# A change to a kernel

A Trainium2 kernel in Tile. Each change is traced through the code before it is run; then its result is given, and at the end why.

## The inputs

From the reference program:

~~~python
D_MODEL = 1024
BATCH = 1
SEQ = 256
DEPTH = 2
CHUNK = 64
D_A = 512
CONV_A_WIDTH = 31
D_B = 512
POOL_WINDOWS = (2, 4, 8, 16)
POOL_GROUPS = len(POOL_WINDOWS)
POOL_GROUP_DIM = D_B // POOL_GROUPS
D_MIX_EVEN = D_A + D_B
IN_EVEN = 2 * D_A + D_B
D_C = 512
CONV_C_WIDTH = 3
D_D = 512
SGU_BLOCK = 128
SGU_HEADS = 4
SGU_HEAD_DIM = D_D // SGU_HEADS
D_MIX_ODD = D_C + D_D
IN_ODD = 3 * D_C + 2 * D_D
D_FF_DENSE = 2816
N_EXPERTS = 8
TOP_K = 2
D_FF_EXPERT = 3584
ALPHA = (2 * DEPTH) ** 0.25
BETA = (8 * DEPTH) ** -0.25
LN_EPS = 1e-5
N_EVEN = (DEPTH + 1) // 2
N_ODD = DEPTH // 2
kernel_name = "hybrid_conv_pool_shortconv_sgu_moe_deepnorm"
~~~

The reference program's inputs, by name, type and shape:

~~~text
x: float32 [1, 256, 1024]
even_w_in: float32 [1, 1024, 1536]
even_conv_a_w: float32 [1, 31, 512]
even_conv_a_b: float32 [1, 512]
even_norm_a_g: float32 [1, 512]
even_norm_a_b: float32 [1, 512]
even_pool_w: float32 [1, 4, 128, 128]
even_pool_scale: float32 [1, 512]
even_w_out: float32 [1, 1024, 1024]
even_ln1_g: float32 [1, 1024]
even_ln1_b: float32 [1, 1024]
even_ffn_w_gate: float32 [1, 1024, 2816]
even_ffn_w_up: float32 [1, 1024, 2816]
even_ffn_w_down: float32 [1, 2816, 1024]
even_ln2_g: float32 [1, 1024]
even_ln2_b: float32 [1, 1024]
odd_w_in: float32 [1, 1024, 2560]
odd_conv_c_w: float32 [1, 3, 512]
odd_sgu_norm_g: float32 [1, 512]
odd_sgu_norm_b: float32 [1, 512]
odd_sgu_w: float32 [1, 4, 128, 128]
odd_sgu_b: float32 [1, 4, 128]
odd_w_out: float32 [1, 1024, 1024]
odd_ln1_g: float32 [1, 1024]
odd_ln1_b: float32 [1, 1024]
odd_router: float32 [1, 1024, 8]
odd_moe_w_gate: float32 [1, 8, 1024, 3584]
odd_moe_w_up: float32 [1, 8, 1024, 3584]
odd_moe_w_down: float32 [1, 8, 3584, 1024]
odd_ln2_g: float32 [1, 1024]
odd_ln2_b: float32 [1, 1024]
~~~

## The kernel

This version passes the check below. Parts that the changes do not touch are left out, as marked.

~~~python
from collections import deque
from contextlib import ExitStack
import concourse.bass as bass
import concourse.tile as tile
from concourse import mybir
from concourse._compat import with_exitstack
F32 = mybir.dt.float32
F32R = mybir.dt.float32r
I32 = mybir.dt.int32
U32 = mybir.dt.uint32
AF = mybir.ActivationFunctionType
OP = mybir.AluOpType
AX = mybir.AxisListType
PSUM = bass.MemoryType.PSUM
P = 128
T = 256
D = 1024
DB = D // P
FF = 2816
FE = 3584
NE = 8
ALPHA = 4.0 ** 0.25
EPS = 1e-5
WIN_TAPS = 31
E_TAPS = 6
LNS = ("even_ln1", "even_ln2", "odd_ln1")
RSQRT_SEED = 0x5F3759DF
HI_BUFS, LO_BUFS = 6, 5
LOOK_HI, LOOK_LO = 4, 3
RAW_BUFS = 8
WAIT = (6, 12, 6, 2)
CARRY = {(1, 0): 1, (1, 1): 2, (0, 0): 3, (0, 1): 3}
IF_AT = 5
CARRY_AT = 1
LAST_CUT = 2
AHEAD = {"ft": (0, 50), "fd": (15, 24), "fa": (2, 18), "fc": (3, 48), "fe": (7, 50), "fb": (8, 56), "f0": (9, 18), "f1": (10, 60)}
IN_HI, IN_LO = (16, 17, 18, -7, -6, -5), (19, 20, -4, -3)
TAIL, TAIL_HI, TAIL_LO = 12, 2, 1
RANK_AT = 3
FILL = (5, 2, 5, 4)
PUMPS = (9, 9, 10, 6, 10)
PLAIN_B, PLAIN_Y = 0, 1
HOLD_EARLY, HOLD_FF = 1, 9
CUT_FF, CUT_GATE = 3, 6
FIRST_CUT = 1
WARM = (6, 0, 0)
FAST1, HI1, LO1 = True, 5, 4
ZL = (1, 3)
TURN_AT = (6, 6)
CAPS = (64, 160, 128, 128, 64, 64, 64, 64)
STARTS = ((0, 0), (2, 4), (6, 7), (1, 11), (4, 11), (5, 14), (3, 18), (7, 21))
class Halves:
    def __init__(self, tiles):
        self.tiles = tiles
    def __getitem__(self, at):
        p, k, f = at
        if isinstance(k, int):
            return self.tiles[k // 4][p, k % 4, f]
        q = k.start // 4
        return self.tiles[q][p, k.start - 4 * q:k.stop - 4 * q, f]
@with_exitstack
def tile_trunk(ctx: ExitStack, tc: tile.TileContext, a: dict, out: bass.AP, caps=CAPS, starts=STARTS,
               stop=None, dump=None):
    nc = tc.nc
    te, ve, se, pe_, sy = nc.tensor, nc.vector, nc.scalar, nc.gpsimd, nc.sync
    ctx.enter_context(tc.manual_schedule())
    consts = ctx.enter_context(tc.tile_pool(name="consts", bufs=1))
    rawp = ctx.enter_context(tc.tile_pool(name="rawp", bufs=RAW_BUFS))
    hip = ctx.enter_context(tc.tile_pool(name="hip", bufs=HI_BUFS))
    lop = ctx.enter_context(tc.tile_pool(name="lop", bufs=LO_BUFS))
    tok = ctx.enter_context(tc.tile_pool(name="tok", bufs=1))
    small = ctx.enter_context(tc.tile_pool(name="small", bufs=4))
    early = ExitStack()
    fx = ctx.enter_context(tc.tile_pool(name="fx", bufs=1, side="right"))
    big = early.enter_context(tc.tile_pool(name="big", bufs=1))
    lnp = early.enter_context(tc.tile_pool(name="lnp", bufs=1))
    psum = ctx.enter_context(tc.tile_pool(name="psum", bufs=4, space=PSUM))
    def bank(tag="mm"):
        return psum.tile([P, 512], F32, name=tag, tag=tag)
    def mm(o, lhsT, rhs, start, stop):
        te.matmul(o, lhsT, rhs, start=start, stop=stop)
    chunks, slot_pools = [], {"ra": rawp}
    raws, his, los, ahead = {}, {}, {}, {}
    state = {"use": 0}
    def cols_chunk(w, c0):
        chunks.append((lambda: w[:, c0:c0 + 256].rearrange("(k p) f -> p k f", p=P), DB, 256))
    def rows_chunk(w, r0):
        chunks.append((lambda: w[r0:r0 + 256, :].rearrange("(k p) f -> p k f", p=P), 2, D))
    def block_chunk(w, r0, c0):
        chunks.append((lambda: w[r0:r0 + 512, c0:c0 + 512].rearrange("(k p) f -> p k f", p=P), 4, 512))
    def raw_half(n):
        c, h = divmod(n, 2)
        src, k, f = chunks[c]
        if c in ahead and ahead[c] in ("whi", "wlo"):
            if c not in raws:
                pool = hip if ahead[c] == "whi" else lop
                raws[c] = [pool.tile([P, k // 2, f], F32, name=ahead[c]) for _ in range(2)]
                for i, r in enumerate(raws[c]):
                    sy.dma_start(r, src()[:, i * k // 2:(i + 1) * k // 2, :])
            return raws[c][h]
        if c not in raws:
            tag = ahead.get(c, "raw")
            raws[c] = slot_pools[tag[:2]].tile([P, k, f], F32, name="raw", tag=tag)
            v = src()
            if c < FIRST_CUT:
                for i in range(2):
                    sy.dma_start(raws[c][:, :, i * P:(i + 1) * P], v[:, :, i * P:(i + 1) * P])
            elif c < len(chunks) - LAST_CUT:
                sy.dma_start(raws[c], v)
            else:
                for i in range(2):
                    sy.dma_start(raws[c][:, i * k // 2:(i + 1) * k // 2, :], v[:, i * k // 2:(i + 1) * k // 2, :])
        return raws[c][:, :, h * P:(h + 1) * P] if k == DB else raws[c][:, h * k // 2:(h + 1) * k // 2, :]
    spare = []
    made = {"hi": 0, "lo": 0}
    plain = set()
    def prep(hi_to, lo_to):
        hi_to, lo_to = (min(v, 2 * len(chunks) - 1) for v in (hi_to, lo_to))
        while made["hi"] <= hi_to:
            n = made["hi"]
            made["hi"] += 1
            r = raw_half(n)
            if n not in his and n not in plain:
                his[n] = hip.tile(list(r.shape), F32R, name="whi")
                se.activation(his[n], r, AF.Copy)
        while made["lo"] <= lo_to:
            n = made["lo"]
            made["lo"] += 1
            if n not in los and n not in plain:
                r = raw_half(n)
                los[n] = lop.tile(list(r.shape), F32R, name="wlo")
                ve.tensor_tensor(los[n], r, his[n].bitcast(F32), op=OP.subtract)
    def spare_half():
        if not spare:
            two = rawp.tile([P, 2, D], F32R, name="held", tag="raw")
            spare.extend((two[:, 0, :], two[:, 1, :]))
        return spare.pop(0)
    def hold(n):
        r = raw_half(n)
        for d in (his, los):
            if n not in d:
                d[n] = spare_half().rearrange("p (k f) -> p k f", k=r.shape[1])
                if d is his:
                    se.activation(his[n], r, AF.Copy)
                else:
                    ve.tensor_tensor(los[n], r, his[n].bitcast(F32), op=OP.subtract)
    def use(count=1):
        n = state["use"]
        state["use"] = n + count
        if count == 1:
            end = n > 2 * len(chunks) - TAIL
            prep(n + (TAIL_HI if end else LOOK_HI), n + (TAIL_LO if end else LOOK_LO))
            return his.get(n), los.get(n)
        prep(n + count, n + count - 1)
        return [(his[m], los[m]) for m in range(n, n + count)]
    def use_plain():
        n = state["use"]
        state["use"] = n + 1
        prep(n + LOOK_HI, n + LOOK_LO)
        return raw_half(n)
    w_in, w_out = a["even_w_in"][0], a["even_w_out"][0]
    fg, fu, fd = a["even_ffn_w_gate"][0], a["even_ffn_w_up"][0], a["even_ffn_w_down"][0]
    o_in, o_out = a["odd_w_in"][0], a["odd_w_out"][0]
    mg, mu, md = a["odd_moe_w_gate"][0], a["odd_moe_w_up"][0], a["odd_moe_w_down"][0]
    eid_reg = {}
    for c0 in (512, 0, 768, 256):
        cols_chunk(w_in, c0)
    for r0 in (0, 512):
        plain.update(2 * len(chunks) + i for i in range(2 * PLAIN_B))
        block_chunk(w_in, r0, 1024)
    for r0 in (512, 768, 0, 256):
        plain.update(2 * len(chunks) + i for i in range(2 * PLAIN_Y * (r0 >= 512)))
        rows_chunk(w_out, r0)
    NFP = FF // 256
    for i in range(NFP):
        cols_chunk(fg, i * 256)
        cols_chunk(fu, i * 256)
        if 0 < i < NFP - 1:
            rows_chunk(fd, (i - 1) * 256)
    for i in (NFP - 2, NFP - 1):
        rows_chunk(fd, i * 256)
    n_odd = 2 * len(chunks)
    for r0 in (0, 512):
        block_chunk(o_in, r0, 2048)
    for c0 in (1536, 1792, 1024, 1280, 512, 768, 0, 256):
        cols_chunk(o_in, c0)
    for r0 in (512, 768, 0, 256):
        rows_chunk(o_out, r0)
    n_moe = 2 * len(chunks)
    NFB = FE // 512
    held_by = {"raw": [-1] * 8}
    held_by.update({tag: [-2] for tag in AHEAD})
    for c in range(max(c1 for _, c1 in AHEAD.values())):
        if c in IN_HI + IN_LO:
            continue
        tag = min((v[0], t) for t, v in held_by.items() if t == "raw" or AHEAD[t][0] <= c < AHEAD[t][1])[1]
        held_by[tag] = held_by[tag][1:] + [c]
        if tag != "raw":
            ahead[n_moe // 2 + c] = tag
    passes = [[(p, n - n0) for p, n0 in starts if 0 <= n - n0 < NFB] for n in range(max(n0 for _, n0 in starts) + NFB)]
    plan = []
    for n, g in enumerate(passes):
        gate = [("g", p, f) for p, f in g]
        up = [("u", p, f) for p, f in g]
        dn = [("d", p, f) for p, f in passes[n - 1]] if n else []
        plan += gate + (dn + up if len(g) > 1 else up + dn)
    plan += [("d", p, f) for p, f in passes[-1]]
    last = starts[-1][0]
    spills, kept = {}, []
    for p, n0 in starts:
        kept = [(m, k) for m, k in kept if m + NFB > n0]
        spills[p] = []
        for _, n in _blocks(caps[p]):
            k = 2 if n == P else 1
            spills[p].append(sum(v for _, v in kept) + k > 4)
            if not spills[p][-1]:
                kept.append((n0, k))
    if len(passes[-1]) == 1 and caps[last] < P:
        plan.insert(len(plan) - 2, plan.pop(len(plan) - 5))
    def expert(p, w, r0, nr, c0, ncol):
        def src():
            if p and p not in eid_reg:
                eid_reg[p] = sy.value_load(ctli[0:1, p:p + 1], min_val=0, max_val=NE - 1)
            if p == 0:
                v = w[0, r0:r0 + nr, c0:c0 + ncol]
            else:
                v = w[bass.ds(eid_reg[p], 1), r0:r0 + nr, c0:c0 + ncol].rearrange("o r f -> (o r) f")
            return v.rearrange("(k p) f -> p k f", p=P)
        chunks.append((src, nr // P, ncol))
    for what, p, f in plan:
        for h in range(2):
            if not any(n == P for _, n in _blocks(caps[p])):
                plain.update((2 * len(chunks), 2 * len(chunks) + 1))
            if what == "d":
                expert(p, md, f * 512 + h * 256, 256, 0, D)
            else:
                expert(p, mg if what == "g" else mu, h * 512, 512, f * 512, 512)
    for tag, cs in (("whi", IN_HI), ("wlo", IN_LO)):
        for c in cs:
            ahead[c + (n_moe // 2 if c > 0 else len(chunks))] = tag
    def stay_warm(n, w, m=None):
        m = w[:, 0:512] if m is None else m
        b = bank("acc") if n else None
        for _ in range(n):
            mm(b[:, :m.shape[1]], w[:, 0:P], m, True, True)
    ev = ctx.enter_context(ExitStack())
    evp = ev.enter_context(tc.tile_pool(name="evp", bufs=1))
    lrow = evp.tile([48, P], F32, name="lrow")
    names = ("even_conv_a_b", "even_norm_a_g", "even_norm_a_b", "even_pool_scale")
    crow = evp.tile([124, P], F32, name="crow")
    vrow = evp.tile([28, P], F32, name="vrow")
    warm = consts.tile([P, 1], F32)
# ... lines 253 to 255 left out
    X = tok.tile([P, 2, D], F32, name="tok")
    for t in range(2):
        sy.dma_start(X[:, t, :], x_in[t * P:(t + 1) * P, :])
    ones = consts.tile([P, P], F32)
    ve.memset(ones, 1.0)
    ident = consts.tile([P, P], F32)
# ... lines 262 to 265 left out
    upper = consts.tile([P, P], F32)
    pe_.affine_select(upper, ones, pattern=[[1, P]], compare_op=OP.is_gt, fill=0.0, base=0,
                      channel_multiplier=-1)
    def bcast(src, n):
        return bass.AP(tensor=src.tensor, offset=src.offset, ap=[[0, P], [1, n]])
    def row_bcast(pool, src, n, name, tag=None):
        t = pool.tile([P, n], F32, name=name, tag=tag or name)
        pe_.dma_start(t, bcast(src, n))
        return t
    vecs = lnp.tile([P, 28], F32, name="vecs")
    convw = evp.tile([P, 124], F32, name="convw")
    lnv = consts.tile([P, 48], F32, name="lnv")
    def vec(n, j):
        i = 4 * names.index(n) + j
        return vecs[:, i:i + 1]
    def load_vecs():
        b = bank()
        te.transpose(b[:, 0:28], vrow, ident[:28, :28])
        te.transpose(b[:, 128:252], crow, ident[:124, :124])
        se.activation(vecs, b[:, 0:28], AF.Copy)
        se.activation(convw, b[:, 128:252], AF.Copy)
    def load_gains():
        b = bank("acc")
        te.transpose(b[:, 0:48], lrow, ident[:48, :48])
        se.activation(lnv, b[:, 0:48], AF.Copy)
    def split_T(src, dst, t):
        for q in range(2):
            b = bank()
            for k in range(4):
                te.transpose(b[:, k * P:(k + 1) * P], src[:, (4 * q + k) * P:(4 * q + k + 1) * P], ident)
            b3 = b.rearrange("p (k f) -> p k f", k=4)
            split(dst[:, 4 * q:4 * q + 4, t * P:(t + 1) * P], dst[:, 4 * q:4 * q + 4, T + t * P:T + (t + 1) * P],
                  b3)
# ... lines 299 to 315 left out
    def turn_split(dst, ln):
        cs = {}
        def turn(t, q, part):
            h = dst[:, 4 * q:4 * q + 4, t * P:(t + 1) * P]
            if part == 0:
                cs[t, q] = evac[0][:, 512 * q:512 * (q + 1)].rearrange("p (k f) -> p k f", k=4)
                gained_T(cs[t, q], t, q, ln)
                se.activation(h, cs[t, q], AF.Copy)
            else:
                ve.tensor_tensor(dst[:, 4 * q:4 * q + 4, T + t * P:T + (t + 1) * P], cs[t, q], h.bitcast(F32),
                                 op=OP.subtract)
        return turn
    def ws_tile(w, xT, b=None, t=None):
# ... lines 329 to 331 left out
        o, ol = b, b[:, :T]
        if t is not None:
            o = ol = b.rearrange("p (s u f) -> p s u f", s=2, u=2)[:, :, t, :]
        for k in range(DB):
            x_, xl = xT[:, k, :], xT[:, k, :T]
            if t is not None:
                x_ = xl = x_.rearrange("p (s u f) -> p s u f", s=2, u=2)[:, :, t, :]
            if k < DB - 1:
# ... lines 340 to 346 left out
    def combine(b, o=None):
        c = evac[0][:, 1024 + T * (evac[1] % 2):][:, 0:T]
        se.activation(c, b[:, T:], AF.Copy)
        if o is None:
            o = evac[0][:, T * (evac[1] % 4):][:, 0:T]
        evac[1] += 1
        ve.tensor_tensor(o, b[:, :T], c, op=OP.add)
        return o
    def wm(o, lh, ll, wh, wl, start, stop):
        mm(o, lh, wh, start, False)
        mm(o, ll, wh, False, False)
        mm(o, lh, wl, False, stop)
    def split(dst_hi, dst_lo, y, scale=None):
        if scale is None:
            se.activation(dst_hi, y, AF.Copy)
            ve.tensor_tensor(dst_lo, y, dst_hi.bitcast(F32), op=OP.subtract)
        else:
            se.activation(dst_hi, y, AF.Copy, scale=scale)
            ve.scalar_tensor_tensor(dst_lo, y, scale, dst_hi.bitcast(F32), op0=OP.mult, op1=OP.subtract)
    def rstd_of(v):
        n = v.shape[1]
        def new(name):
            return small.tile([P, n], F32, name=f"{name}{n}", bufs=4 if n == 1 else 2)
        def times(y, h):
            u = new("ln_u")
            if n == 1:
                ve.tensor_scalar(u, y, y, h, op0=OP.mult, op1=OP.mult)
            else:
                ve.tensor_tensor(u, y, y, op=OP.mult)
                ve.tensor_tensor(u, u, h, op=OP.mult)
            return u
# ... lines 378 to 388 left out
    def aggregate(st):
        mv = small.tile([P, 2], F32, name="ln_mv")
        ve.bn_aggr(mv, st)
        return mv
    def half(h):
        return slice(h * 512, (h + 1) * 512)
    def stats(parts):
        st = small.tile([P, len(parts), 6], F32, name="ln_st")
        for i, s in enumerate(parts):
            ve.bn_stats(st[:, i, :], s)
        return aggregate(st)
    def residual(xres, acc, t, h, st):
        s = slice(h * 512, (h + 1) * 512)
        ve.scalar_tensor_tensor(xres[:, t, s], xres[:, t, s], ALPHA, acc, op0=OP.mult, op1=OP.add)
        ve.bn_stats(st[:, h, :], xres[:, t, s])
    quick = {}
    def unit(t, st, fast):
# ... lines 406 to 408 left out
        off = small.tile([P, 1], F32, name="ln_off")
        if fast:
# ... lines 411 to 415 left out
            diag = lnp.tile([P, P], F32, name="rstds", bufs=2)
# ... lines 417 to 424 left out
    def level(t):
        if t in quick:
            for h in range(2):
                r = X[:, t, half(h)]
                se.activation(r, r, AF.Copy, scale=quick[t][1])
    def affine(gb, t, h):
        r = X[:, t, half(h)]
        ve.tensor_tensor(r, r, gb[0][:, half(h)], op=OP.mult)
        ve.tensor_tensor(r, r, gb[1][:, half(h)], op=OP.add)
    def gains(which, rows):
        for i, w in enumerate(("_g", "_b")):
            pe_.dma_start(rows[:, i, :], bcast(a[which + w][0], D))
        return rows[:, 0, :], rows[:, 1, :]
    def residual_ln(acc, lhs, ws, which, turn, nxt, more, last=False):
        sts = [small.tile([P, 2, 6], F32, name="ln_st") for _ in range(2)]
        left = [[(h, i) for h in range(2) for i in range(len(ws))] for _ in range(2)]
        if which == "even_ln1":
            left[0].sort(key=lambda o: (o[1] > 1, o[1] if o[1] < 2 else 0))
        def rows(t, upto):
            while left[t] and len(left[t]) > 2 * len(ws) - upto:
                h, i = left[t].pop(0)
                s = half(h)
                lh, ll = lhs(i, t)
                wm(acc[t][h], lh, ll, ws[i][0][:, 0, s], ws[i][1][:, 0, s], False, i == len(ws) - 1)
        rows(0, 8)
        rows(1, 8 if last else TURN_AT[0])
        for h in range(2):
            residual(X, acc[0][h], 0, h, sts[0])
        unit(0, sts[0], not last)
        residual(X, acc[1][0], 1, 0, sts[1])
        if last:
# ... lines 456 to 460 left out
        turn(0, 0, 1)
        if not last:
            residual(X, acc[1][1], 1, 1, sts[1])
        turn(0, 1, 1)
        at = state["use"]
        prep(state["use"] + (more if last or not FAST1 else HI1), made["lo"] - 1)
        unit(1, sts[1], FAST1 and not last)
        prep(state["use"] + more, state["use"] + (0 if last else more - 1 if not FAST1 else LO1))
        if last:
            stay_warm(WAIT[0], ws[-1][0][:, 0, :])
# ... lines 471 to 473 left out
        for part in range(2):
            for q in range(2):
                turn(1, q, part)
        if not last:
            prep(at + more, at + more - 1)
        nxt(0, 1)
# ... lines 480 to 485 left out
    def out_proj(yT, hook=None, plain_y=None):
        acc = [[bank("acc") for _ in range(2)] for _ in range(2)]
        ks = (4, 5, 6, 7, 0, 1, 2, 3)
        def lhs(i, t):
            return yT[:, ks[i], t * P:(t + 1) * P], yT[:, ks[i], T + t * P:T + (t + 1) * P]
        for i in range(4):
            w = use() if plain_y is None else use_plain()
            for t in range(2):
                if plain_y is None:
                    lh, ll = lhs(i, t)
                for h in range(2):
                    s = slice(h * 512, (h + 1) * 512)
                    if plain_y is not None:
                        mm(acc[t][h], plain_y[:, i, t * P:(t + 1) * P], w[:, 0, s], i == 0, False)
                        continue
                    wm(acc[t][h], lh, ll, w[0][:, 0, s], w[1][:, 0, s], i == 0, False)
            if hook is not None:
                hook(i)
        return acc, lambda i, t: lhs(4 + i, t), use(4)
    raw_half(0)
    raw_half(2)
    sy.dma_start(crow, a["even_conv_a_w"][0].rearrange("k (j p) -> (k j) p", p=P))
    for i, n in enumerate(names):
        sy.dma_start(vrow[4 * i:4 * i + 4, :], a[n][0].rearrange("(j p) -> j p", p=P))
    sy.dma_start(vrow[16:28, :], a["odd_conv_c_w"][0].rearrange("k (j p) -> (k j) p", p=P))
    m0 = evp.tile([P, 4, T], F32, name="m0")
    m1 = evp.tile([P, 4, P], F32, name="m1")
    ramp = evp.tile([P, 4, 16], F32, name="ramp", tag="prod", bufs=3)
# ... lines 514 to 520 left out
    xT = big.tile([P, DB, 2 * T], F32R, name="big")
# ... lines 522 to 525 left out
    gw = evp.tile([P, 4, P], F32, name="gw")
# ... lines 527 to 536 left out
    if PLAIN_B:
        x32 = rawp.tile([P, DB, T], F32, name="x32", tag="raw")
# ... lines 539 to 541 left out
    CP = WIN_TAPS - 1
    hc = evp.tile([P, 4, CP + T], F32, name="hc")
    ve.memset(hc[:, :, :CP], 0.0)
    def ws3(w):
        b = bank()
        for k in range(DB):
            mm(b[:, :T], w[0][:, k, :], xT[:, k, :T], k == 0, False)
            mm(b[:, :T], w[0][:, k, :], xT[:, k, T:], False, False)
        for k in range(DB):
            mm(b[:, :T], w[1][:, k, :], xT[:, k, :T], False, k == DB - 1)
        return b[:, :T]
    z = evp.tile([P, 4, T], F32, name="z")
    bg = deque()
    def pump(n):
        for _ in range(min(n, len(bg))):
            bg.popleft()()
    def tap(j, k):
        return hc[:, j, k:k + T], convw[:, 4 * k + j:4 * k + j + 1]
    held = [fx.tile([P, n, P], F32, name="diag", tag=tag) for n, tag in ((16, "ft"), (4 * E_TAPS - 16, "fd"))]
    def diag(j, k):
        n = E_TAPS * j + k
        return held[n // 16][:, n % 16, :]
    def make_diags():
        for j in range(4):
            for k in range(E_TAPS):
                w = tap(j, k)[1]
                if j < 2:
                    ve.tensor_scalar(diag(j, k), ident, w, None, op0=OP.mult)
                else:
                    se.activation(diag(j, k), ident, AF.Copy, scale=w)
    def vtap(j, k):
        ve.scalar_tensor_tensor(z[:, j, :], *tap(j, k), z[:, j, :], op0=OP.mult, op1=OP.add)
    def conv_of(js):
        for j in js:
            b = bank()
            for k in range(E_TAPS):
                mm(b[:, :T], diag(j, k), tap(j, k)[0], k == 0, k == E_TAPS - 1)
            se.activation(z[:, j, :], b[:, :T], AF.Identity, bias=vec("even_conv_a_b", j))
        for k in range(E_TAPS, WIN_TAPS):
            for j in js:
                bg.append(lambda j=j, k=k: vtap(j, k))
    sig = {}
    for pair in range(2):
        for h in range(2):
            s = ws3(use())
            sig[h] = evp.tile([P, T], F32, name=f"sig{h}")
# ... lines 588 to 598 left out
    bt = evp.tile([P, 2, 512], F32, name="bt")
# ... lines 600 to 616 left out
    yT = Halves([fx.tile([P, 4, 2 * T], F32R, name=f"yT{q}", tag=f"f{q}") for q in range(2 - PLAIN_Y)])
    pooled = evp.tile([P, 4, T], F32, name="pooled")
# ... lines 619 to 630 left out
    yb = evp.tile([P, 4, T], F32, name="yb")
# ... lines 632 to 639 left out
    def conv_norm(i):
# ... lines 641 to 649 left out
        mv = small.tile([P, 2, 2], F32, name="ln_mv2", bufs=1)
        for t, b in enumerate(bs):
            st = small.tile([P, 1, 6], F32, name="ln_st1", bufs=2)
# ... lines 653 to 660 left out
    def conv_out(q):
        b = bank()
        for jj in range(2):
            for t in range(2):
                te.transpose(b[:, jj * T + t * P:jj * T + (t + 1) * P],
                             zn[:, t, (2 * q + jj) * P:(2 * q + jj + 1) * P], ident)
        for jj in range(2):
            j = 2 * q + jj
            s = evp.tile([P, T], F32, name="prod", bufs=3)
            se.activation(s, b[:, jj * T:(jj + 1) * T], AF.Silu, scale=vec("even_norm_a_g", j),
                          bias=vec("even_norm_a_b", j))
            split(yT[:, j, :T], yT[:, j, T:], s)
# ... lines 673 to 686 left out
    def dumped(which, *stacks):
        if stop == which:
            for st in stacks:
                st.close()
            for t in range(2):
                sy.dma_start(dump[t * P:(t + 1) * P, :], X[:, t, :])
        return stop == which
    ffs = ExitStack()
    hT = {}
    def ff_down(i):
        for j in range(2):
            wh, wl = use()
            y = hT[i, j]
            for t in range(2):
                for h in range(2):
                    s = slice(h * 512, (h + 1) * 512)
                    wm(acc[t][h], y[:, t * P:(t + 1) * P], y[:, T + t * P:T + (t + 1) * P], wh[:, 0, s],
                       wl[:, 0, s], i == 0 and j == 0, False)
    def ff_hidden(i, j, bg_, bu):
        sg = combine(bg_)
        se.activation(sg, sg, AF.Silu)
        s = combine(bu)
        ve.tensor_tensor(s, s, sg, op=OP.mult)
        y = ffp.tile([P, 2 * T], F32R, name="ffh")
        split(y[:, :T], y[:, T:], s)
        hT[i, j] = y
    first, firsts = [], []
    def ff_first(t, part):
        if t == part == 0:
            first.extend(use(4))
            firsts.extend(bank() for _ in range(4))
        for i in range(CUT_FF) if part == 0 else range(CUT_FF, 4):
            ws_tile(first[i], x1T, firsts[i], t)
    acc, lhs, ws = out_proj(yT, hook, yb if PLAIN_Y else None)
    ev.close()
    fe = ctx.enter_context(tc.tile_pool(name="fe", bufs=1, side="right"))
    evac.append(fe.tile([P, 2048], F32, name="evac", tag="fe"))
    evac.append(0)
    ffp = ffs.enter_context(tc.tile_pool(name="ffp", bufs=4))
    x1T = big.tile([P, DB, 2 * T], F32R, name="big")
    gb = gains("even_ln1", fx.tile([P, 2, D], F32, name="rows", tag="fd"))
# ... lines 728 to 747 left out
    def ff_lhs(i, t):
        y = hT[NFP - 2 + i // 2, i % 2]
        return y[:, t * P:(t + 1) * P], y[:, T + t * P:T + (t + 1) * P]
    ffs.close()
    fy = ctx.enter_context(tc.tile_pool(name="fy", bufs=1, side="right"))
    slot_pools.update(ra=rawp, f0=fx, f1=fx, fd=fx, ft=fx, fe=fe, fa=fy, fb=fy, fc=fy)
    fa = fy.tile([P, 2, 1024], F32, name="fa")
    fb = fy.tile([P, 2 * 1024 + 4], F32, name="fb")
    fc = fy.tile([P, 4, 512], F32, name="fc")
# ... lines 757 to 767 left out
    def gate_rows(t, part):
        if t == part == 0:
            first.extend(use(4))
            firsts.extend(bank() for _ in range(2))
        b = firsts[t]
        for k in range(CUT_GATE) if part == 0 else range(CUT_GATE, DB):
            wh, wl = first[k // 2]
            wm(b, x2T[:, k, t * P:(t + 1) * P], x2T[:, k, T + t * P:T + (t + 1) * P], wh[:, k % 2, :],
               wl[:, k % 2, :], k == 0, k == DB - 1)
        if part == 0:
            return
        se.activation(vd[:, t, :], b, AF.Gelu_apprx_tanh)
    def gate_norm(t):
        mv = stats([vd[:, t, :]])
        rs = rstd_of(mv[:, 1:2])
        ve.scalar_tensor_tensor(vd[:, t, :], vd[:, t, :], mv[:, 0:1], sgg, op0=OP.subtract, op1=OP.mult)
        ve.scalar_tensor_tensor(vd[:, t, :], vd[:, t, :], rs, sgb, op0=OP.mult, op1=OP.add)
    x2T = Halves([fx.tile([P, 4, 2 * T], F32R, name=f"x2T{q}", tag=f"f{q}") for q in range(2)])
    residual_ln(acc, ff_lhs, ws, "even_ln2", turn_split(x2T, "even_ln2"), gate_rows, 4 + 3)
    evac[0] = fx.tile([P, 2048], F32, name="evac2", tag="fd")
    gb = gains("even_ln2", fe.tile([P, 2, D], F32, name="rows2", tag="fe"))
# ... lines 789 to 794 left out
    yT = big.tile([P, DB, 2 * T], F32R, name="big")
# ... lines 796 to 839 left out
    rt = lnp.tile([P, DB, NE], F32, name="rt")
    pe_.dma_start(rt, a["odd_router"][0].rearrange("(k p) e -> p k e", p=P))
    tri = [[0, 2], [1, NE]]
    iota_e2 = consts.tile([P, 2, NE], F32)
    pe_.iota(iota_e2, pattern=tri, base=0, channel_multiplier=0, allow_small_or_imprecise_dtypes=True)
    vals = consts.tile([P, 6, NE], F32)
    pe_.iota(vals[:, 4, :], pattern=[[1, NE]], base=0, channel_multiplier=0, allow_small_or_imprecise_dtypes=True)
    iota_p = consts.tile([P, NE, NE], F32)
    pe_.iota(iota_p, pattern=[[1, NE], [0, NE]], base=0, channel_multiplier=0,
             allow_small_or_imprecise_dtypes=True)
    keyofs = consts.tile([P, NE], F32)
# ... lines 851 to 853 left out
    capt = consts.tile([P, NE], F32)
    for p in range(NE):
        ve.memset(capt[:, p:p + 1], float(caps[p]))
    slots = {}
    for base, n in {(b0, n0) for c in caps for b0, n0 in _blocks(c)}:
        t_ = consts.tile([P, P], F32, name=f"slot{base}_{n}")
        pe_.iota(t_.rearrange("p (a s) -> p a s", s=n), pattern=[[0, P // n], [1, n]], base=base + 1,
                 channel_multiplier=0, allow_small_or_imprecise_dtypes=True)
        slots[base, n] = t_
    def cst(shape, name, dt=F32):
        return consts.tile(shape, dt, name=name)
    m8, idx, idf = cst([P, 2, NE], "m8"), cst([P, 2, NE], "idx", U32), cst([P, 2, NE], "idf")
    xrT = []
    def logits_T(t, q, part):
        if part == 0:
            if not xrT:
                two = big.tile([P, 2, DB, P], F32, name="xrt", tag="big")
                xrT.extend(two[:, i] for i in range(2))
            gained_T(xrT[t][:, 4 * q:4 * q + 4, :], t, q, "odd_ln1")
    def logits(t, part):
        if part:
            return
        b = bank()
        for k in range(DB):
            mm(b[:, :NE], xrT[t][:, k, :], rt[:, k, :], k == 0, k == DB - 1)
        ve.max(m8[:, t, :], b[:, :NE])
        ve.max_index(idx[:, t, :], m8[:, t, :], b[:, :NE])
    se.activation(warm, warm, AF.Exp)
    acc, lhs, ws = out_proj(yT)
    gb = gains("odd_ln1", fx.tile([P, 2, D], F32, name="rows", tag="fd"))
# ... lines 884 to 908 left out
    def gating():
        ve.tensor_scalar(sm[:, 2, :], sm[:, 1, :], 1.0, None, op0=OP.add)
        ve.reciprocal(sm[:, 2, :], sm[:, 2, :])
        ve.tensor_tensor(sm[:, 3, :], sm[:, 1, :], sm[:, 2, :], op=OP.mult)
        ve.tensor_tensor(e1, e1, sm[:, 2, :, None].to_broadcast([P, 2, NE]), op=OP.mult)
        ve.tensor_tensor(e2, e2, sm[:, 3, :, None].to_broadcast([P, 2, NE]), op=OP.mult)
        ve.tensor_tensor(gates, e1, e2, op=OP.add)
        ve.tensor_copy(cnt, bc[:, 0:8])
    mop = ctx.enter_context(tc.tile_pool(name="mop", bufs=2, reuse_waits="tile"))
    events = {}
    clock = {"n": 0, "free": 0}
    def later(d, f, *args):
        events.setdefault(clock["n"] + d, []).append((f, args))
    def tick():
        clock["n"] += 1
        for f, args in events.pop(clock["n"], ()):
            f(*args)
    def drain():
        while events:
            tick()
    def step():
        tick()
        n = state["use"]
        return use(), raw_half(n)
# ... lines 933 to 936 left out
    ctli = cst([P, NE + 1], "ctli", I32)
    def ranking():
        key, rank = cst([P, NE], "key"), cst([P, NE], "rank")
        ve.scalar_tensor_tensor(key, cnt, 8.0, keyofs, op0=OP.mult, op1=OP.add)
        c = mop.tile([P, 6, NE, NE], F32, name="bypos", tag="mh", bufs=2)
# ... lines 942 to 952 left out
    many = {}
    def nth(what):
        many[what] = many.get(what, -1) + 1
        return many[what]
    def part_of(pool, tag, n, shape, dt):
        i = nth(tag)
        if i == 0:
            many[tag, 0] = pool.tile([P, n] + shape, dt, name=tag + "s", tag=tag)
        return many[tag, 0][:, i % n]
    def keep(pool, tag):
        if tag not in many:
            many[tag] = pool.tile([P, 4, 512], F32R, name=tag + "k", tag=tag)
        return many[tag]
    def slot64(i):
        if i % 4 == 0:
            return own()[:, 0:512].rearrange("p (k s) -> p k s", s=64)
        if "f1" not in many:
            many["f1"] = fx.tile([P, 3, DB, 64], F32, name="f1k", tag="f1")
        return many["f1"][:, i % 4 - 1]
    def own():
        if "fe" not in many:
            many["fe"] = fe.tile([P, 2048], F32, name="fek", tag="fe")
        return many["fe"]
    def picked(wide):
        i = nth(wide)
        if not wide:
            return slot64(i - 1) if i else mop.tile([P, DB, 64], F32, name="xg0", tag="xgw", bufs=1)
        return mop.tile([P, DB, 2 * P], F32R, name="xgw", bufs=1) if i % 2 else \
            fx.tile([P, DB, 2 * P], F32R, name="xgw2", tag="f0")
    def taker(p, wide):
        i = nth(("sgT", wide))
        if p in (0, last):
            return mop.tile([P, T], F32R if wide else F32, name="sgT", bufs=1)
        if not wide:
            return own()[:, 512 + T * (i % 6):][:, 0:T]
        return keep(fy, "fa")[:, 2:4, :].rearrange("p a (k s) -> p (a k) s", s=T)[:, i % 4, :]
    def plain_picked(xg, q, b):
        se.activation(xg[:, 4 * q:4 * q + 4, 0:b.shape[2]], b, AF.Copy)
    def first_picked(xg, q, b):
        for k in range(4):
            c = 4 * q + k
            g_, b_ = (lnv[:, 16 * LNS.index("odd_ln1") + i + c:][:, :1] for i in (0, 8))
            if k < 2:
                se.activation(xg[:, c, :], b[:, k, :], AF.Identity, scale=g_, bias=b_)
            else:
                ve.tensor_scalar(xg[:, c, :], b[:, k, :], g_, b_, op0=OP.mult, op1=OP.add)
    def gather(p, bi):
        base, n = blocks[p][bi]
        it, wide = slots[base, n], n == P
        S = mop.tile([P, 2, P], F32, name="S", bufs=2)
# ... lines 1003 to 1005 left out
        G = S
        if p == last:
            G = mop.tile([P, 2, P], F32, name="S", bufs=2)
# ... lines 1009 to 1012 left out
        def pick(q):
            b = bank()
            for k in range(4):
                for t in range(2):
                    mm(b[:, k * n:(k + 1) * n], X[:, t, (4 * q + k) * P:(4 * q + k + 1) * P], S[:, t, 0:n],
                       t == 0, t == 1)
            ks = slice(4 * q, 4 * q + 4)
            b = b[:, 0:4 * n].rearrange("p (k f) -> p k f", k=4)
            if wide:
                later(1, split, xg[:, ks, 0:n], xg[:, ks, n:2 * n], b)
            else:
                later(1, first_picked if (p, bi) == (0, 0) else plain_picked, xg, q, b)
        def flip():
            b = bank()
            for t in range(2):
                te.transpose(b[:, t * P:(t + 1) * P], G[:, t, :], ident)
            o = Sg[p, bi] = taker(p, wide)
            later(1, se.activation, o.bitcast(F32) if p == last else o, b[:, :T], AF.Copy)
# ... lines 1031 to 1034 left out
        return flip
    sgate, mh = {}, {}
    def late():
        if "fd" not in many:
            many["fd"] = fx.tile([P, 2048], F32, name="fdk", tag="fd")
        return many["fd"]
    def row0():
        i = nth("row0") % 2
        return late()[:, 512 * i:512 * (i + 1)]
    def over_halves(p, mms):
        kinds = [n for _, n in blocks[p]]
        for pair in range(2):
            got = [(h,) + step() for h in (2 * pair, 2 * pair + 1)] if len(kinds) > 1 else None
            if got is None:
                for h in (2 * pair, 2 * pair + 1):
                    mms[kinds[0]](h, 0, *step())
                continue
            for bi in (1, 0) if pair == 0 else (0, 1):
                for h, w, raw in got:
                    mms[kinds[bi]](h, bi, w, raw)
    def project(what, p, f):
        bs = [bank() for _ in blocks[p]]
        def wide_mm(h, bi, w, raw):
            for j in range(2):
                k = 2 * h + j
                l = Xg[p, bi][:, k, :]
                wm(bs[bi], l[:, 0:P], l[:, P:2 * P], w[0][:, j, :], w[1][:, j, :], k == 0, k == DB - 1)
        def narrow_mm(h, bi, w, raw):
            for j in range(2):
                k = 2 * h + j
                for c in range(2):
                    mm(bs[bi][64 * c:64 * c + 64, 0:256], Xg[p, bi][:, k, :], raw[:, j, 256 * c:256 * c + 256],
                       k == 0, k == DB - 1)
        def slim_mm(h, bi, w, raw):
            for j in range(2):
                for c in range(2):
                    at = 64 * j + 32 * c
                    mm(bs[bi][at:at + 32, 0:256], Xg[p, bi][:, 2 * h + j, 0:32], raw[:, j, 256 * c:256 * c + 256],
                       h == 0, h == 3)
# ... lines 1074 to 1076 left out
    def shaped(p, f, what, bi, v):
# ... lines 1078 to 1085 left out
        if what == "g":
            if p == 0:
                s = mop.tile([P, n], F32, name="sgate", bufs=1)
            elif n == 512:
                s = row0()
            else:
                i = 4 + nth("sgate") % 4
                s = late()[:, n * i:n * (i + 1)]
            if slim:
                s = s[0:64]
            sgate[p, f, bi] = s
            se.activation(s, v, AF.Silu)
            return
        s = sgate.pop((p, f, bi))
        ve.tensor_tensor(s, v, s, op=OP.mult)
        later(1, turned, p, f, bi, s)
    def turned(p, f, bi, s):
        b = bank()
        m, n = s.shape
        for k in range(n // P):
            te.transpose(b[:, k * m:(k + 1) * m], s[:, k * P:(k + 1) * P], ident[:m, :m])
        later(1, parted if n == 512 else copied, p, f, bi, b[:, 0:n // P * m])
    def parted(p, f, bi, v):
        y = mop.tile([P, 4, 2 * P], F32R, name="mh", bufs=2)
        split(y[:, :, 0:P], y[:, :, P:2 * P], v.rearrange("p (k s) -> p k s", k=4))
        mh.setdefault((p, f), {})[bi] = y
    def copied(p, f, bi, v):
        y = part_of(fy, "fb", 8, [256], F32) if p else mop.tile([P, 256], F32, name="mh0", tag="mh", bufs=2)
        y = y[:, 0:v.shape[1]]
        ve.tensor_copy(y, v)
        mh.setdefault((p, f), {})[bi] = y
    macc, ysum = {}, {}
    def down(p, f):
        rows = mh.pop((p, f))
        spill = spills[p]
        for bi, (_, n) in enumerate(blocks[p]):
# ... lines 1122 to 1124 left out
        def ends_of(bi, j):
            return (f == 0 or spill[bi]) and j == 0, (f == NFB - 1 or spill[bi]) and j == 3
        def wide_mm(j, bi, w, raw):
            l = rows[bi][:, j, :]
            for h in range(2):
                s = slice(h * 512, (h + 1) * 512)
                wm(macc[p, bi][h], l[:, 0:P], l[:, P:2 * P], w[0][:, 0, s], w[1][:, 0, s], *ends_of(bi, j))
        def narrow_mm(j, bi, w, raw):
            n = blocks[p][bi][1]
            at = (j % 2 * 2 + j // 2) * n
            for c in range(P // n):
                mm(macc[p, bi][0][n * c:n * c + n, :], rows[bi][:, at:at + n], raw[:, 0, 8 * n * c:8 * n * (c + 1)],
                   *ends_of(bi, j))
        over_halves(p, {P: wide_mm, 64: narrow_mm, 32: narrow_mm})
        if f == NFB - 1 and p == last:
            return
        for bi in range(len(blocks[p])):
            if spill[bi]:
                later(1, spilled, p, f, bi, macc[p, bi])
        if f == NFB - 1:
            for bi in range(len(spill)):
                if spill[bi]:
                    ends.append((p, bi))
# ... lines 1148 to 1154 left out
        at = max(clock["n"] + 2, clock["free"])
# ... lines 1156 to 1167 left out
    def spilled(p, f, bi, banks):
        if f == 0:
            ysum[p, bi] = [part_of(fy, "fc", 4, [512], F32)[:, 0:b.shape[1]] for b in banks]
        for y, b in zip(ysum[p, bi], banks):
            if f == 0:
                ve.tensor_copy(y, b)
            else:
                ve.tensor_tensor(y, y, b, op=OP.add)
    parts = {}
    def settle(p, bi, h):
        y = (ysum if spills[p][bi] else macc)[p, bi][h]
        hi, lo = (keep(fy, "fa")[:, i, :] for i in range(2))
        split(hi, lo, y)
        parts[p, bi, h] = hi, lo
    def settled(p, bi):
        if spills[p][bi]:
            parts[p, bi] = ysum[p, bi][0]
            return
        b = macc[p, bi][0]
        y = parts[p, bi] = part_of(fy, "fc", 4, [512], F32)[:, 0:b.shape[1]]
        se.activation(y, b, AF.Copy)
    def gate(p, t):
        return gates[:, t, 0:1] if p == 0 else gateP[:, t, p:p + 1]
    def scatter(p, bi, t, h):
        b = bank()
        for i, y in enumerate(parts[p, bi, h]):
            mm(b, Sg[p, bi][:, t * P:(t + 1) * P], y, i == 0, i == 1)
        later(1, taken, p, t, half(h), b)
    def scatter_few(p, bi, t, i):
        n = blocks[p][bi][1]
        for h in range(2):
            b, c = bank(), 64 // n * h + i
            r, b = slice(n * c, n * c + n), b[:, 0:8 * n]
            mm(b, Sg[p, bi][r, t * P:(t + 1) * P], parts[p, bi][r, :], True, True)
            later(1, taken, p, t, slice(8 * n * c, 8 * n * c + 8 * n), b)
    def taken(p, t, s, b):
        r = total[0][:, t, s]
        ve.scalar_tensor_tensor(r, b, gate(p, t), r, op0=OP.mult, op1=OP.add)
    gathers = {}
    at = len(passes)
    for n, g in reversed(list(enumerate(passes))):
        for p in [p for p, f in reversed(g) if n and f == 0]:
            at = min(at, n)
            for bi in reversed(range(len(blocks[p]))):
                at -= 1
                gathers[("u",) + passes[at][-1]] = (p, bi)
    total_at = plan.index(("d", starts[0][0], NFB - 1)) - 3
    flip = gather(0, 0)
    gating()
    prep(state["use"] + FILL[0], state["use"] + FILL[1])
    drain()
    for t in range(2):
        for h in range(2):
            affine(gb, t, h)
    later(4, flip)
    prep(state["use"] + FILL[2], state["use"] + FILL[3])
    total = []
    def start_total():
        total.append(fx.tile([P, 2, D], F32, name="total", tag="ft"))
        for i in range(4):
            t, s = i // 2, slice(i % 2 * 512, (i % 2 + 1) * 512)
            later(1 + 3 * i, pe_.tensor_scalar, total[0][:, t, s], X[:, t, s], ALPHA, None, OP.mult)
    def over_capacity():
        R = total[0]
        flag = nc.values_load(ctli[0:1, NE:NE + 1], min_val=0, max_val=1)
        with tc.If(flag > 0):
            capE, over = cst([P, NE], "capE"), cst([P, 2, NE], "over")
            c = small.tile([P, NE, NE], F32, name="bypos", bufs=1)
            ve.tensor_tensor(c, oh, capt[:, :, None].to_broadcast(sq), op=OP.mult)
            ve.tensor_reduce(capE, c.rearrange("p a e -> p e a"), axis=AX.X, op=OP.add)
            for t in range(2):
                ve.tensor_tensor(over[:, t, :], s1[:, t, :], capE, op=OP.is_gt)
            ve.tensor_tensor(over, over, gates, op=OP.mult)
            xf = fx.tile([P, DB, T], F32, name="xf", tag="f0")
            for t in range(2):
                for q in range(2):
                    b = bank()
                    for k in range(4):
                        te.transpose(b[:, k * P:(k + 1) * P], X[:, t, (4 * q + k) * P:(4 * q + k + 1) * P], ident)
                    se.activation(xf[:, 4 * q:4 * q + 4, t * P:(t + 1) * P], b.rearrange("p (k f) -> p k f", k=4),
                                  AF.Copy)
            for e in range(NE):
                with tc.For_i(0, FE, P) as f0:
                    wgu = fy.tile([P, 2, DB, P], F32, name="fbgu", tag="fc")
                    for i, w in enumerate((mg, mu)):
                        sy.dma_start(wgu[:, i], w[e][:, bass.ds(f0, P)].rearrange("(k p) f -> p k f", p=P))
                    wdt = fx.tile([P, D], F32, name="fbd", tag="f1")
                    sy.dma_start(wdt, md[e][bass.ds(f0, P), :])
                    bs = [bank(), bank()]
                    for i in range(2):
                        for k in range(DB):
                            mm(bs[i][:, :T], wgu[:, i, k, :], xf[:, k, :], k == 0, k == DB - 1)
                    s = mop.tile([P, T], F32, name="fbh", tag="mh", bufs=2)
                    se.activation(s, bs[0][:, :T], AF.Silu)
                    ve.tensor_tensor(s, s, bs[1][:, :T], op=OP.mult)
                    for t in range(2):
                        for h in range(2):
                            sl = slice(h * 512, (h + 1) * 512)
                            b = bank()
                            mm(b, s[:, t * P:(t + 1) * P], wdt[:, sl], True, True)
                            ve.scalar_tensor_tensor(R[:, t, sl], b, over[:, t, e:e + 1], R[:, t, sl], op0=OP.mult,
                                                    op1=OP.add)
    F = {}
    def carry(t, h):
        F[t, h] = bank("acc" if t else "mm")
        mm(F[t, h], ident, total[0][:, t, half(h)], True, False)
    end = len(plan) - len(passes[-1])
    for n, item in enumerate(plan):
        if n == RANK_AT:
            ranking()
        if n == total_at:
            start_total()
        if item in gathers:
            later(1, gather, *gathers[item])
        if n == end - IF_AT:
            drain()
            for c in range(made["hi"] // 2, len(chunks)):
                raw_half(2 * c)
            over_capacity()
        if n == end - CARRY_AT:
            for (t, h), d in CARRY.items():
                if d < 4:
                    later(d, carry, t, h)
        if n >= end:
            drain()
        if n == len(plan) - 1:
            for (t, h), d in CARRY.items():
                if d >= 4:
# ... lines 1296 to 1301 left out
    lnf = mop.tile([P, 2, D], F32, name="lnf", tag="xgw", bufs=1)
    for i, n in enumerate(("odd_ln2_g", "odd_ln2_b")):
        pe_.dma_start(lnf[:, i, :], bcast(a[n][0], D))
    for bi in range(len(blocks[last])):
        if spills[last][bi]:
            spilled(last, NFB - 1, bi, macc[last, bi])
        else:
            n = len(macc[last, bi])
            ysum[last, bi] = [row0() for _ in range(n)]
            if n == 1:
# ... lines 1312 to 1317 left out
    for t in range(2):
        for h in range(2):
            nb = len(blocks[last])
            for bi in range(nb):
                if (t, h) not in F:
                    F[t, h] = bank()
                y, r = (ysum[last, bi][h], slice(0, P)) if blocks[last][bi][1] == P else \
                    (ysum[last, bi][0], slice(64 * h, 64 * h + 64))
                mm(F[t, h], Sg[last, bi][r, t * P:(t + 1) * P].bitcast(F32), y[r],
                   bi == 0 and (t, h) not in CARRY, bi == nb - 1)
    mv = small.tile([P, 2, 2], F32, name="ln_mv2", bufs=1)
    less = small.tile([P, 2], F32, name="ln_less", bufs=1)
    y = total[0]
    for t in range(2):
        st = small.tile([P, 2, 6], F32, name="ln_st")
        for h in range(2):
            if (t, h) not in CARRY:
                ve.tensor_tensor(y[:, t, half(h)], F[t, h], y[:, t, half(h)], op=OP.add)
                F[t, h] = y[:, t, half(h)]
# ... lines 1337 to 1342 left out
    for t in range(2):
        for h in range(2):
            r = y[:, t, half(h)]
            ve.scalar_tensor_tensor(r, r, rs[:, t:t + 1], lnf[:, 0, half(h)], op0=OP.mult, op1=OP.mult)
            ve.tensor_tensor(r, r, lnf[:, 1, half(h)], op=OP.add)
            sy.dma_start(out[0][t * P:(t + 1) * P, half(h)], r)
def _blocks(c):
    return [(i, P) for i in range(0, c - P + 1, P)] + ([(c - c % P, c % P)] if c % P else [])
_INS = ["x", "even_w_in", "even_conv_a_w", "even_conv_a_b", "even_norm_a_g", "even_norm_a_b", "even_pool_w",
# ... lines 1352 to 1355 left out
def kernel(**inputs):
# ... lines 1357 to 1361 left out
    for name in _INS:
        v = _np.ascontiguousarray(inputs[name])
        arrays[f"in_{name}"] = v
        args[name] = nc.dram_tensor(f"in_{name}", v.shape, mybir.dt.from_np(v.dtype), kind="ExternalInput").ap()
    o = nc.dram_tensor("out_0", (1, T, D), F32, kind="ExternalOutput").ap()
# ... lines 1367 to 1371 left out
~~~

## The check

Each version is built for the chip and then run in the instruction-level simulator with its race detector on. The run must end, and the outputs must be finite and agree with the reference within bounds. A version can fail by a data race, a semaphore race, a deadlock, NaN or inf, wrong values, a read of memory that it has not written, or a refusal by the build. The simulator fills memory that was never written with NaN and refuses most reads of bytes that still belong to an earlier tile. Tile gives a tile its slot at its first write; tiles of one tag take their slots in the order in which the code first writes them, while other ready work may be reordered; a deadlock over slots is found when the kernel is built. The race detector takes semaphore waits and drains, with what follows from them, as order. Queue order serves between TensorE's matmuls and transposes, except in the row-tile case below; on another engine it does not order a compute instruction's write after an earlier compute instruction's read, whatever the distance. It also counts as data races, when nothing orders them, two engines on one PSUM bank and 32-partition quadrant, reads included; two matmuls from different row tiles of one tiling mode into one bank and quadrant; and two Pool instructions in which different Q7 cores both read or both write the same 16 partitions, the cores being counted from each operand's start partition. A wait on an engine's compute instruction covers its earlier compute instructions. Most reads of SBUF or PSUM bytes last written under another tensor's name are refused, padding included.

## Change 1, to the kernel above

~~~diff
--- before.py
+++ after.py
@@ -30,11 +30,11 @@
 RAW_BUFS = 8
 WAIT = (6, 12, 6, 2)
 CARRY = {(1, 0): 1, (1, 1): 2, (0, 0): 3, (0, 1): 3}
-IF_AT = 5
+IF_AT = 10
 CARRY_AT = 1
 LAST_CUT = 2
-AHEAD = {"ft": (0, 50), "fd": (15, 24), "fa": (2, 18), "fc": (3, 48), "fe": (7, 50), "fb": (8, 56), "f0": (9, 18), "f1": (10, 60)}
-IN_HI, IN_LO = (16, 17, 18, -7, -6, -5), (19, 20, -4, -3)
+AHEAD = {"ft": (0, 50), "fd": (20, 24), "fa": (2, 18), "fc": (3, 48), "fe": (7, 50), "fb": (8, 56), "f0": (9, 18), "f1": (10, 60)}
+IN_HI, IN_LO = (15, 16, 17), (18, 19)
 TAIL, TAIL_HI, TAIL_LO = 12, 2, 1
 RANK_AT = 3
 FILL = (5, 2, 5, 4)
@@ -88,6 +88,8 @@
         chunks.append((lambda: w[r0:r0 + 256, :].rearrange("(k p) f -> p k f", p=P), 2, D))
     def block_chunk(w, r0, c0):
         chunks.append((lambda: w[r0:r0 + 512, c0:c0 + 512].rearrange("(k p) f -> p k f", p=P), 4, 512))
+    def raw_queue(c):
+        return se if c >= n_moe // 2 and c % 2 else sy
     def raw_half(n):
         c, h = divmod(n, 2)
         src, k, f = chunks[c]
@@ -95,8 +97,9 @@
             if c not in raws:
                 pool = hip if ahead[c] == "whi" else lop
                 raws[c] = [pool.tile([P, k // 2, f], F32, name=ahead[c]) for _ in range(2)]
+                v = src()
                 for i, r in enumerate(raws[c]):
-                    sy.dma_start(r, src()[:, i * k // 2:(i + 1) * k // 2, :])
+                    raw_queue(c).dma_start(r, v[:, i * k // 2:(i + 1) * k // 2, :])
             return raws[c][h]
         if c not in raws:
             tag = ahead.get(c, "raw")
@@ -106,10 +109,11 @@
                 for i in range(2):
                     sy.dma_start(raws[c][:, :, i * P:(i + 1) * P], v[:, :, i * P:(i + 1) * P])
             elif c < len(chunks) - LAST_CUT:
-                sy.dma_start(raws[c], v)
+                raw_queue(c).dma_start(raws[c], v)
             else:
                 for i in range(2):
-                    sy.dma_start(raws[c][:, i * k // 2:(i + 1) * k // 2, :], v[:, i * k // 2:(i + 1) * k // 2, :])
+                    raw_queue(c).dma_start(raws[c][:, i * k // 2:(i + 1) * k // 2, :],
+                                           v[:, i * k // 2:(i + 1) * k // 2, :])
         return raws[c][:, :, h * P:(h + 1) * P] if k == DB else raws[c][:, h * k // 2:(h + 1) * k // 2, :]
     spare = []
     made = {"hi": 0, "lo": 0}
@@ -218,13 +222,14 @@
     if len(passes[-1]) == 1 and caps[last] < P:
         plan.insert(len(plan) - 2, plan.pop(len(plan) - 5))
     def expert(p, w, r0, nr, c0, ncol):
+        on = raw_queue(len(chunks))
         def src():
-            if p and p not in eid_reg:
-                eid_reg[p] = sy.value_load(ctli[0:1, p:p + 1], min_val=0, max_val=NE - 1)
+            if p and (p, on) not in eid_reg:
+                eid_reg[p, on] = on.value_load(ctli[0:1, p:p + 1], min_val=0, max_val=NE - 1)
             if p == 0:
                 v = w[0, r0:r0 + nr, c0:c0 + ncol]
             else:
-                v = w[bass.ds(eid_reg[p], 1), r0:r0 + nr, c0:c0 + ncol].rearrange("o r f -> (o r) f")
+                v = w[bass.ds(eid_reg[p, on], 1), r0:r0 + nr, c0:c0 + ncol].rearrange("o r f -> (o r) f")
             return v.rearrange("(k p) f -> p k f", p=P)
         chunks.append((src, nr // P, ncol))
     for what, p, f in plan:
@@ -237,7 +242,7 @@
                 expert(p, mg if what == "g" else mu, h * 512, 512, f * 512, 512)
     for tag, cs in (("whi", IN_HI), ("wlo", IN_LO)):
         for c in cs:
-            ahead[c + (n_moe // 2 if c > 0 else len(chunks))] = tag
+            ahead[n_moe // 2 + c] = tag
     def stay_warm(n, w, m=None):
         m = w[:, 0:512] if m is None else m
         b = bank("acc") if n else None
@@ -1257,7 +1262,7 @@
                     for i in range(2):
                         for k in range(DB):
                             mm(bs[i][:, :T], wgu[:, i, k, :], xf[:, k, :], k == 0, k == DB - 1)
-                    s = mop.tile([P, T], F32, name="fbh", tag="mh", bufs=2)
+                    s = mop.tile([P, T], F32, name="fbh", tag="sgate", bufs=1)
                     se.activation(s, bs[0][:, :T], AF.Silu)
                     ve.tensor_tensor(s, s, bs[1][:, :T], op=OP.mult)
                     for t in range(2):
@@ -1281,7 +1286,7 @@
             later(1, gather, *gathers[item])
         if n == end - IF_AT:
             drain()
-            for c in range(made["hi"] // 2, len(chunks)):
+            for c in range(made["hi"] // 2, state["use"] // 2 + RAW_BUFS):
                 raw_half(2 * c)
             over_capacity()
         if n == end - CARRY_AT:
~~~

### Trace

1. The hunks, in order.
   - Constants: `IF_AT` 5→10; tag `fd`'s window becomes (20, 24); `IN_HI, IN_LO` become (15, 16, 17), (18, 19), and the negative (tail) entries go.
   - `raw_queue(c)`: expert chunks of odd absolute index load from ScalarE's queue, the rest from Sync.
   - `raw_half`: its DMAs, except those of the `c < FIRST_CUT` branch, go through `raw_queue`, and the hip/lop branch calls `src()` once.
   - `expert`: `eid_reg` is keyed by (p, engine), and the register is loaded on that engine.
   - `ahead[n_moe // 2 + c]`: positive entries only.
   - `fbh`: tag `mh`, bufs 2, becomes tag `sgate`, bufs 1, in `mop`.
   - The prefetch before the If stops at `state["use"] // 2 + RAW_BUFS`.

2. Names and parity. `raw_queue` reads `n_moe`, which is assigned further down. Is it called too early? The first printed loads, `raw_half(0)` and `raw_half(2)`, and every `expert` call come after `n_moe = 2 * len(chunks)`. Chunks before the MoE: 4+2+4 = 10, FFN 33 gives 43, odd layer 2+8+4 gives 57. So `n_moe // 2` = 57, and MoE chunk 0 (absolute 57) goes on ScalarE. `on = raw_queue(len(chunks))` runs before the append, so it sees the same index that `raw_half` later passes. Register engine and DMA engine agree for every chunk.

3. Legality. The Trainium skill's DMA page gives plain HWDGE copies to both SP and ACT, so an F32 HBM-to-SBUF load from `se` is allowed. Each plan item has two consecutive chunks, hence one per parity, so both registers of an expert are loaded at its first gate item. That is at most seven expert registers on ScalarE, as Sync holds. All of them are loaded before the If: expert 7's first item is in group 21, and the If is in group 25.

4. Is `ctli` written before ScalarE loads from it? Groups 0 to 3 give 2+3+3+3 = 11 items. Group 4 starts with g(0,4) as item 11 and g(2,0) as item 12, chunks 24 and 25. `use` prepares hi to n+4, so chunk 24 is touched near chunk 22, in item 11. `ranking()` is called at item 3. Its body is partly left out, but its position is earlier. The order closes.

5. Assignment of early chunks, run by hand. c0 ft; c1 raw; c2 fa; c3 fc; c4–6 raw; c7 fe; c8 fb; c9 f0; c10 f1; c11–14 raw, which makes eight raw. c15–17 go to hip as six half tiles (HI_BUFS = 6). c18–19 go to lop as four halves (LO_BUFS = 5). c20 goes to fd, c21 ft, c22 raw, c23 fc. All halves are 4 KiB per partition, for [P,1,1024] and [P,2,512] alike.
   The first wide hi copies belong to chunk 24 and come after chunks 15–19 are consumed (items 7 to 9). In fd, chunk 20 is consumed by item 10, while `late()` first writes `fdk` after g(2,0). The older user of fd, `gb`, is read by `affine` before the loop. No fd user overlaps another.

6. Can a slot wait on ScalarE's queue deadlock? A DMA there holds up later activations. Chunk c is issued at about the use of c−2, and the chunk whose raw slot it takes has all its uses traced earlier. Under `manual_schedule` every such wait points backwards in trace order, so no cycle forms. The ahead tags (ft, fc, fe, fb, f1) likewise have their later tiles written after the chunk's use.

7. Where the If now lies. The plan has 8·7·3 = 168 items and `end` = 167. Group 25 occupies 157 to 160: g(7,4), u(7,4), d(3,6), d(7,3). The pop and insert give g(7,6) 163, u(7,6) 164, d(7,5) 165, d(7,4) 166, d(7,6) 167. Old position: 162. New position: 157, before pass 3's last down. So what of pass 3 is alive across the If?

8. `mh`: `parted` for (3,6) has run in the drain and is read only at item 159. Old tag `mh` would have competed with it; `fbh` now takes `sgate`. That tag serves only `p == 0`, done long before, with [P,256] F32 tiles. `fbh` is [P,T] = [P,256] F32, the same size, and is written by the Silu before each read. Closed by `if p == 0: s = mop.tile([P, n], F32, name="sgate", bufs=1)`.

9. `xf` in f0: wide picks alternate, expert 2 f0, expert 1 `xgw`, expert 3 f0 again. Expert 3's gates and ups end with u(3,6) in group 24, before item 157. No later reader of `xgw2` remains.

10. `fbd` in f1: narrow picks after expert 0 are `slot64(0)` for 6, indices 1 to 3 for 1's tail, 4 and 5, then `slot64(4)` for 7. Since 4 % 4 = 0, expert 7 reads `own()`, tag fe. The f1 users are finished.

11. `fbgu` in fc: is the `fc` part tile still needed? Spills: kept sums give 1, 3, 3, then 3 and 4 for expert 1; expert 4 would make 5 and spills; expert 5 makes 4, expert 3 makes 3, expert 7 makes 3. Expert 3 is not spilled and is wide, so it uses `settle`, which writes `fa`. Expert 7 ends in `row0()`, tag fd. Nothing reads fc parts after the drain at 157.

12. PSUM: open across the If are expert 3's two acc banks and expert 7's one. `over_capacity` calls only `bank()`, tag mm, whose banks are drained. Two live tiles never share a bank, so no `first_mm` clear reaches the open sums.

13. Prefetch: at 157 `use` is 2·(57+314) = 742 halves, chunk 371. The range ends below 379, so chunks 371–378 fill exactly the eight raw slots; 363–370 are all consumed. The total is 393 chunks, so no index runs past the list. Later chunks come through `prep`.

14. Carry at 166 reads `total`. The last two of expert 3's scatters used to be flushed by the If's drain at 162; now all of them must run in ticks. `step()` ticks four times per item, so items 160–165 give 24 ticks for two settles and four scatters. The scheduling lines in `down` and `finish` are partly left out; the printed `at = max(clock["n"] + 2, clock["free"])` gives no sign of a longer backlog, since the drain at 157 emptied the queue. The adds into `total` commute with the If's adds.

15. Forecast. The riskiest new access is the move of the If ahead of d(3,6). It is closed for `mh` by the `sgate` tag, for fc by expert 3 not spilling, and for f0 by u(3,6) lying earlier. The remaining doubts are the unseen scatter spacing and ScalarE register loads. A pass is expected.

Verdict before the run: it passes the check (chance of passing: 80 in 100).

### Result

The version passed the check. It also gave the right result on a Trainium2 chip.

## Why change 1 passed

A near version deadlocked:

~~~text
DeadlockException: Deadlock detected!
Tile fbh_9668 (needed by I-9599, BassTileConditionalBlock from kernel.py::1238) is waiting for a slot of tag 'mh' of pool 'mop' (bufs=2); only 1 of that tag's slots is held (by mh_9555), but this control-flow block can't start until as many are free as its body uses.
If the tiles on a line above must be live at the same time, raise bufs= for their tag or give some of them another tag.
  line 1372, in kernel: with tile.TileContext(nc) as tc:
~~~

From that version to this one:

~~~diff
--- before.py
+++ after.py
@@ -1263,5 +1263,5 @@
                         for k in range(DB):
                             mm(bs[i][:, :T], wgu[:, i, k, :], xf[:, k, :], k == 0, k == DB - 1)
-                    s = mop.tile([P, T], F32, name="fbh", tag="mh", bufs=2)
+                    s = mop.tile([P, T], F32, name="fbh", tag="sgate", bufs=1)
                     se.activation(s, bs[0][:, :T], AF.Silu)
                     ve.tensor_tensor(s, s, bs[1][:, :T], op=OP.mult)
~~~

The place most likely to break is the If, moved earlier. With `IF_AT = 10` and `end` = 167 it is built before item 157, while d(3,6) is item 159. By the end of the `drain()` ahead of `over_capacity()`, `parted` for pass (3,6) has run, so its tile `y = mop.tile([P, 4, 2 * P], F32R, name="mh", bufs=2)` stays live across the If until `down` reads it.

The line that keeps this right is `s = mop.tile([P, T], F32, name="fbh", tag="sgate", bufs=1)`. That tag's other printed user is guarded by `if p == 0`, and expert 0's last gate item lies in group 6, so the slot is free.

The near version differs only in that line, with `tag="mh", bufs=2`. Its message names `fbh_9668` as waiting on 'mh' with one of two slots held by `mh_9555`, likely the (3,6) tile. The message states the rule: the control-flow block "can't start until as many are free as its body uses". The holder is released only after a read traced behind the If, which cannot start, so the build found a cycle and nothing reached a chip. At `IF_AT = 5` the If stood before item 162, behind d(3,6), which protected the passing kernel's `mh` tag. The version shown passed in the simulator and, separately, gave the right result on the chip.

The trace in hindsight. Step 8 decided it: it found the `mh` tile of (3,6) live across the If and closed it by the `sgate` tag, the very tag change that separates this version from the deadlocked one. Recounting the plan indices, spills, slots and chunks: no step that the verdict rests on is false. Two details are loose. Step 8 says that `parted` for (3,6) ran in the drain, but u(7,3), item 156, ticks four times after u(3,6), so it may have run there; either way it has run by the end of the drain. Step 3 places an expert's register loads at its first gate item, but with `use` preparing to n+4 they are traced in the item before, as step 4 counts for chunk 24. Several steps rested on lines left out: step 8 on `n` in `shaped`, step 12 on the tags of the `macc` banks in `down`, step 4 on `ranking`, and step 14 on the scatter spacing. Step 6 leaned on an unprinted property of `manual_schedule`; the result shows that this version's slot waits build without a cycle. Both doubts left in step 15, the scatter spacing and the register loads, are settled for this version by the check and the chip run.

To carry over. When a Tile `If` is moved earlier past the last reader of a pool tile, check for every tag that the block's body allocates that enough slots are free at the new place, since the block does not start while too few of a tag's slots are free.
